# A change to a kernel

A Trainium2 kernel in Tile. Each change is traced through the code before it is run; then its result is given, and at the end why.

## The inputs

From the reference program:

~~~python
D_MODEL = 1024
BATCH = 1
SEQ = 256
DEPTH = 2
CHUNK = 64
QBLOCK = 64
N_EVEN = (DEPTH + 1) // 2
N_ODD = DEPTH // 2
A_HEADS = 8
A_HEAD_DIM = 64
A_WIDTH = A_HEADS * A_HEAD_DIM
IDX_HEADS = 16
IDX_DIM = 64
TOPK_MAX = 256
REL_BUCKETS = 32
REL_MAX_DIST = 128
B_GROUPS = 8
B_GROUP_DIM = 64
B_WIDTH = B_GROUPS * B_GROUP_DIM
B_CHUNK = 128
C_HEADS = 8
C_KEY_DIM = 128
C_VAL_DIM = 128
C_WIDTH = C_HEADS * C_VAL_DIM
D_FF = 2816
CONV_WIDTH = 3
EPS = 1e-6
AB_SPLITS = (A_WIDTH, A_WIDTH, A_WIDTH, IDX_HEADS * IDX_DIM, IDX_DIM, IDX_HEADS, B_WIDTH, B_WIDTH)
AB_IN = sum(AB_SPLITS)
C_SPLITS = (C_HEADS * C_KEY_DIM, C_HEADS * C_KEY_DIM, C_WIDTH, C_WIDTH)
C_IN = sum(C_SPLITS)
F32 = jnp.float32
DEPTH_2 = 1
DELTA_HEAD_DIM = 128
DELTA_WIDTH = D_MODEL // 2
N_DELTA_HEADS = DELTA_WIDTH // DELTA_HEAD_DIM
SHORT_CONV = 5
POOL_WINDOWS = (2, 4, 8, 16)
N_POOL_GROUPS = len(POOL_WINDOWS)
POOL_WIDTH = D_MODEL - DELTA_WIDTH
POOL_GROUP_DIM = POOL_WIDTH // N_POOL_GROUPS
def setup_inputs(seed=0):
    out = dict(first_inputs(seed))
    for name, value in second_inputs(seed + 1).items():
        if name != "x":
            out[name + "_2"] = value
    return out
def setup_inputs(seed=0):
    import zlib
    import numpy as np
    out = dict(_drawn_inputs(seed))
    spreads = {}
    factors = {'ab_b_s': 4.099,
     'norm_mix_w_2': 3.061,
     'head_norm_w_2': 6.738,
     'pool_scale_2': 3.982,
     'norm_ffn_w_2': 4.169,
     'norm_final_w_2': 2.833}
    for name, (base, spread) in spreads.items():
        noise = np.random.default_rng([zlib.crc32(name.encode()), seed]).standard_normal(out[name].shape)
        drawn = base * np.exp(spread * noise) if base else spread * noise
        out[name] = __import__('jax').numpy.asarray(drawn.astype(out[name].dtype))
    for name, factor in factors.items():
        out[name] = (out[name] * factor).astype(out[name].dtype)
    return out
~~~

## The kernel

This version passes the check below. Parts that the changes do not touch are left out, as marked.

~~~python
from contextlib import ExitStack
import numpy as np
import concourse.bass as bass
import concourse.tile as tile
from concourse import mybir
F32 = mybir.dt.float32
F32R = mybir.dt.float32r
U8 = mybir.dt.uint8
AF = mybir.ActivationFunctionType
OP = mybir.AluOpType
AX = mybir.AxisListType
PSUM = bass.MemoryType.PSUM
# ... lines 13 to 51 left out
class Kernel:
    def __init__(self, ctx, tc, I, out, dbg=None, stop=99):
        self.tc, self.nc, self.I, self.out, self.dbg, self.stop = tc, tc.nc, I, out, dbg, stop
# ... lines 55 to 73 left out
    def load(self, tile_ap, src):
        self.nc.sync.dma_start(tile_ap, src)
    def param(self, tile_ap, src):
        self.nc.gpsimd.dma_start(tile_ap, src)
    def row_bc(self, src_row, n, parts=128):
        return bass.AP(tensor=src_row.tensor, offset=src_row.offset, ap=[[0, parts], [1, n]])
    def gains(self, more=1):
        I = self.I
# ... lines 82 to 84 left out
        while len(self.gain_rows) < min(self.gain_at + 1 + more, len(rows)):
# ... lines 86 to 90 left out
    def blk(self, w2, k0, nk, c0, ncol):
        return {"src": w2[k0 * 128:(k0 + nk) * 128, c0:c0 + ncol].rearrange("(k p) c -> p k c", p=128), "nk": nk, "nc": ncol}
    def plan(self):
        I, u = self.I, []
# ... lines 95 to 99 left out
        def rows(w2, c0, order=(0, 2, 4, 6)):
            for k0 in order[::2]:
                b = self.blk(w2, k0, 4, c0, 512)
# ... lines 103 to 144 left out
    def prepare(self):
        b, k0, k1, c0, c1 = self.units[self.pos + len(self.ready)]
# ... lines 147 to 149 left out
        v = b["v"][:, k0:k1, c0:c1]
        h = self.spl.tile([128, 1024], F32R, name="wh")
        l = self.spl.tile([128, 1024], F32R, name="wl")
        hv = h.rearrange("p (k c) -> p k c", k=k1 - k0)
        lv = l.rearrange("p (k c) -> p k c", k=k1 - k0)
        nc.scalar.copy(hv, v)
# ... lines 156 to 162 left out
    def fetch(self, b):
        t = self.rawp.tile([128, 2048], F32, name="w")
        b["v"] = t[:, : b["nk"] * b["nc"]].rearrange("p (k c) -> p k c", k=b["nk"])
        self.load(b["v"], b["src"])
    def take(self, nk, ncol, final=False):
        while len(self.ready) <= (0 if final else self.ahead) and self.pos + len(self.ready) < len(self.units):
# ... lines 169 to 173 left out
    def split_x(self, h, l, src):
        self.nc.scalar.copy(h, src)
        self.nc.vector.tensor_tensor(l, src, h.bitcast(F32), op=OP.subtract)
# ... lines 177 to 197 left out
    def formA(self, ps, x, k0, first, last, final=False):
        wh, wl = self.take(2, 512, final)
        xh, xl = x
        for u, t in ((0, 0), (1, 0), (0, 1), (1, 1)) if final else ((0, 0), (0, 1), (1, 0), (1, 1)):
                k = k0 + u
# ... lines 203 to 277 left out
    def normT(self, g, i=0, between=()):
# ... lines 279 to 284 left out
        for t, q in self.norm(g, xn, i):
# ... lines 286 to 293 left out
            self.nc.scalar.copy(a, pv)
            late.append((a, b, pv))
        while late:
# ... lines 297 to 299 left out
    def out_steps(self, y, segs):
        ps, seen, out = {}, {}, []
        def step(c, k0, i, last):
            if c not in ps:
                ps[c] = [self.acc(), self.acc()]
            self.formA(ps[c], y[k0], i, c not in seen, last, last and len(ps) == 2 and c == segs[-1][0])
# ... lines 306 to 309 left out
        for n, (c, k0) in enumerate(segs):
            final = all(a != c for a, _ in segs[n + 1:])
            for i in (0, 2):
                out.append(lambda c=c, k0=k0, i=i, last=final and i == 2: step(c, k0, i, last))
        return out
    @staticmethod
    def weave(main, side, rest=0):
        n, m, done = len(main), len(side), 0
        for i, f in enumerate(main):
            f()
            want = min(m, m * (i + 1) // (n - rest))
            while done < want:
# ... lines 322 to 341 left out
        nc, I, per = self.nc, self.I, self.per
# ... lines 343 to 352 left out
    def params(self, pool):
        nc, I, per = self.nc, self.I, self.per
# ... lines 355 to 378 left out
        def conv(l):
            p = self.transposes([stage[:, 4 * l + i, :] for i in range(4)])
            nc.scalar.copy(self.cw[l], four(p)[:, :, :44])
# ... lines 382 to 394 left out
        nc, I = self.nc, self.I
# ... lines 396 to 419 left out
    def mixer_ab(self):
        nc, I, sm = self.nc, self.I, self.sm
        with ExitStack() as st:
            sp = st.enter_context(self.tc.tile_pool(name="s1", bufs=1))
# ... lines 424 to 452 left out
            nc.scalar.copy(bs, bt[:8, :384])
# ... lines 454 to 459 left out
            nc.scalar.copy(kiw, p[:80, :S])
# ... lines 461 to 479 left out
            def index_keys_turned():
                p = self.transposes([dup[:, t].rearrange("p d c -> p (d c)") for t in range(2)])
                nc.scalar.copy(ikT, p[:, :S])
            def bias_part(i):
                p = self.tp()
                nc.tensor.matmul(p, self.flip, brev[:, 2 * i:2 * i + 2, :], start=True, stop=True)
                nc.scalar.copy(bias[:, 2 * i:2 * i + 2, :], p.rearrange("p (a c) -> p a c", a=2))
            def spatial(i):
                if i < 2:
                    p = self.transposes([ws[:, 4 * i + j, :] for j in range(4)])
                    nc.scalar.copy(wsT[:, 4 * i:4 * i + 4, :], p.rearrange("p (a c) -> p a c", a=4))
# ... lines 491 to 580 left out
            def turn(t, q):
                if q == 0:
                    pT[t] = b8()
                for kt in range(t + 1):
                    p = self.transposes([pr[t][:, 4 * q + j, kt * 128:(kt + 1) * 128] for j in range(4)])
                    nc.scalar.copy(pT[t].rearrange("p h (k c) -> p k h c", k=2)[:, kt, 4 * q:4 * q + 4, :],
# ... lines 587 to 596 left out
            def v_done(ps):
                for t in range(2):
                    nc.scalar.copy(vt[:, t, :], ps[t])
# ... lines 600 to 637 left out
            held = []
            main = pairs(qT, 0.125) + pairs(kT) + self.formA_steps(x, v_done)
            main += self.formA_steps(x, held.append) + self.formA_steps(x, held.append)
            self.along(main, {
# ... lines 642 to 645 left out
                11: ((expo, 1, range(4, 8)), (turns[0],), (share, 1, 0)), 12: ((turn, 1, 0), (share, 1, 1)),
                13: ((turn, 1, 1), (expo, 0, range(8))), 14: ((share, 0, 0), (share, 0, 1), (turns[1],)),
                15: ((turn, 0, 0), (turns[2],)), 16: ((turn, 0, 1), (values, 1)), 17: ((values, 0), (turns[3],))})
            gv_done(held[0])
            gu_done(held[1])
# ... lines 651 to 657 left out
        nc, I, sm = self.nc, self.I, self.sm
# ... lines 659 to 716 left out
    def mixer_c(self):
        nc, I, sm = self.nc, self.I, self.sm
        with ExitStack() as st:
            sp = st.enter_context(self.tc.tile_pool(name="s3", bufs=1))
# ... lines 721 to 723 left out
            at = sp.tile([128, 8, 2, 128], F32, name="at")
# ... lines 725 to 727 left out
            for t in range(2):
                for c in range(2):
                    nc.scalar.copy(self.half(t, c), self.sums[c][t])
# ... lines 731 to 756 left out
            def i_done(c):
                def f(ps):
                    for t in range(2):
                        nc.scalar.copy(iv[:, t, c * 512:(c + 1) * 512], ps[t])
                return f
            def gate_done(c):
                def f(ps):
                    for t in range(2):
                        gts = gt[:, t, c * 512:(c + 1) * 512]
                        nc.scalar.activation(gts, ps[t], AF.Tanh, scale=0.5)
                        nc.vector.scalar_tensor_tensor(gts, gts, 1.0, ps[t], op0=OP.add, op1=OP.mult)
# ... lines 768 to 827 left out
            def tiles(hp):
# ... lines 829 to 832 left out
                nc.scalar.copy(ax[:, 2 * hp:2 * hp + 2, :], two(p[:, :256]))
# ... lines 834 to 898 left out
    def mixer_d(self):
        nc, I, sm = self.nc, self.I, self.sm
        with ExitStack() as st:
            sp = st.enter_context(self.tc.tile_pool(name="s5", bufs=1))
# ... lines 903 to 939 left out
            def to_tokens(src, dst, t):
                p = self.transposes([src[:, h, t * 128:(t + 1) * 128] for h in range(4)])
                nc.scalar.copy(dst[:, t], four(p))
# ... lines 943 to 949 left out
            def rates(i):
                if i == 0:
                    p = self.mm()
                    self.formB(p[:, :S], x)
                    nc.scalar.copy(abT, p[:16, :S])
# ... lines 955 to 991 left out
            def keys(i):
# ... lines 993 to 1002 left out
                else:
                    t = i - 3
                    p = self.transposes([kt[:, t, h, :] for h in range(4)])
                    nc.scalar.copy(kT[0][:, :, t * 128:(t + 1) * 128], four(p))
# ... lines 1007 to 1046 left out
            def turned(n):
                g = groups[n]
                p = self.transposes([T[g][:, h, :] for h in range(4)])
                nc.scalar.copy(U[g], four(p))
# ... lines 1051 to 1057 left out
            def level(n):
                li, g = 1 + n // 4, groups[n % 4]
                d, t = g
                def first():
                    W1[g] = wk.tile([128, 4, 128], F32, name="W1", bufs=3)
                    nc.scalar.copy(W1[g], four(product(Cn[g], U[g])))
# ... lines 1064 to 1066 left out
                def third():
                    if li < 6:
                        p = self.transposes([U[g][:, h, :] for h in range(4)])
                        nc.scalar.copy(T[g], four(p))
# ... lines 1071 to 1105 left out
            def pool_load(gi):
# ... lines 1107 to 1111 left out
                nc.scalar.copy(buf[:, 16:272], p[:, :S])
                pool[gi] = buf
            def pool_sum(gi):
                buf = pool[gi]
                cur, first, step, i = buf[:, :280], 0, 1, 1
                while step < 2 << gi:
# ... lines 1118 to 1144 left out
            def start(d):
# ... lines 1146 to 1148 left out
                nc.scalar.copy(vn[g], p)
# ... lines 1150 to 1152 left out
            def state(d):
                p = into(self.tp() if d else self.mm(), kd[d, d], vn[d, d])
                st1[d] = t4(wk, "st1")
                (nc.scalar.copy if d else nc.vector.tensor_copy)(st1[d], p)
            def fresh(d):
# ... lines 1158 to 1164 left out
                nc.scalar.copy(vn[o], four(p))
# ... lines 1166 to 1168 left out
                for h in range(4):
                    hc = slice(h * 128, (h + 1) * 128)
                    nc.tensor.matmul(p[:, hc], DT[0, t][:, h, :], vn[0, t][:, h, :], start=True, stop=False)
                    nc.tensor.matmul(p[:, hc], DT[1, t][:, h, :], vn[1, t][:, h, :], start=False, stop=False)
                    nc.tensor.matmul(p[:, hc], qdec[d][:, h, :], st1[d][:, h, :], start=False, stop=True)
                sso = sm.tile([128, 4], F32, name="sso4")
                ov[t] = wk.tile([128, 512], F32, name="ov")
                for h in range(4):
                    nc.scalar.activation(four(ov[t])[:, h, :], four(p)[:, h, :], AF.Square, scale=sc[:, 4 * t + h:4 * t + h + 1],
                                         accum_out=sso[:, h:h + 1])
                r = self.rstd(sso, 1.0 / 128, 4)
                nc.gpsimd.tensor_scalar(r, r, 0.5, None, op0=OP.mult)
                nc.gpsimd.tensor_tensor(r, r, sc[:, 4 * t:4 * t + 4], op=OP.mult)
                for h in range(4):
                    nc.vector.scalar_tensor_tensor(ov[t][:, h * 128:(h + 1) * 128], four(p)[:, h, :], r[:, h:h + 1], ghd,
                                                   op0=OP.mult, op1=OP.mult)
                nc.vector.tensor_tensor(ov[t], ov[t], gz[0][:, t, :], op=OP.mult)
            y = []
            def outputs_turned(t):
                if t == 0:
                    y.extend(self.spl.tile([128, D], F32R, name="xn", bufs=2).rearrange("p (k c) -> p k c", k=4) for _ in range(2))
                p = self.transposes([ov[t][:, h * 128:(h + 1) * 128] for h in range(4)])
                cs = slice(t * 128, (t + 1) * 128)
                self.split_x(y[0][:, :, cs], y[1][:, :, cs], four(p))
            gz = []
            def z_done(ps):
                gz.append(sp.tile([128, 2, 512], F32, name="kT"))
                for t in range(2):
                    nc.scalar.activation(gz[0][:, t, :], ps[t], AF.Tanh, scale=0.5)
                    nc.vector.scalar_tensor_tensor(gz[0][:, t, :], gz[0][:, t, :], 1.0, ps[t], op0=OP.add, op1=OP.mult)
            call = lambda f, *a: lambda: f(*a)
            rates(0)
            self.weave(qkv(4, kT), [call(rates, i) for i in (1, 2, 3)])
            vs, qs = qkv(8, vT), qkv(0, qT)
            column = lambda n: vs[n]()
            for step in (((pool_load, 0), (keys, 0), (keys, 1), (rates, 4)),
                         ((pool_sum, 0), (pool_load, 1), (keys, 2), (decays, 0)),
                         ((pool_mean, 0), (exps, 0), (pool_load, 2), (keys, 3), (keys, 4), (pool_sum, 1), (decays, 1)),
                         ((pool_mean, 1), (exps, 1), (products, 0), (pool_out, 0), (pool_load, 3), (decays, 2), (pool_sum, 2)),
                         ((pool_low, 0), (exps, 2), (pool_mean, 2), (matrix, 0), (pool_out, 1), (column, 0), (decays, 3),
                          (pool_sum, 3)),
                         ((pool_low, 1), (exps, 3), (pool_mean, 3), (matrix, 1), (products, 1), (pool_out, 2), (turned, 0),
                          (column, 1)),
                         ((pool_low, 2), (matrix, 2), (pool_out, 3), (turned, 1), (column, 2)),
                         ((pool_low, 3), (matrix, 3), (turned, 2), (column, 3)),
                         ((column, 4), (turned, 3))):
                for f, n in step:
                    f(n)
            lv = self.pipeline([lambda n=n: level(n) for n in range(24)], (0, 1, 3))
            dense = [lambda: [to_tokens(vT[0], vt, t) for t in range(2)]]
            for n in range(5):
                dense.append(qs[n])
                if n < 4:
                    dense.append(call(late_decays, n))
            self.weave(lv[:24], dense + [call(queries, i) for i in (2, 3, 0, 1)])
            for f in lv[24:]:
                f()
            out = self.out_steps({0: y, 4: yP}, ((0, 4), (1, 4), (0, 0), (1, 0)))
            def experts():
                self.x_stack.close()
                for b, *_ in self.units:
                    if "v" not in b:
                        self.fetch(b)
                raw2 = self.ctx.enter_context(self.tc.tile_pool(name="raw2", bufs=self.RAW2, side="right"))
                self.expert_plan()
                self.slots += [self.rawp] * 2 + [raw2] * self.RAW2
                self.expert_ahead(len(self.slots))
            self.along(self.formA_steps(x, z_done) + out, {
                0: ((start, 0),), 1: ((start, 1),), 2: ((state, 0), (state, 1)), 3: ((fresh, 0), (fresh, 1), (experts,)),
                4: ((outputs, 0),), 5: ((outputs, 1),), 6: ((outputs_turned, 0),), 7: ((outputs_turned, 1),)})
        self.rate_h = None
        self.dump("h6", self.h.rearrange("p a b -> p (a b)"))
    def expert_plan(self):
        wg, wu, wd = [self.I[f"expert_w_{n}_2"][0] for n in ("gate", "up", "down")]
        src = []
        for e in range(NE):
            for w in (wg, wu):
                src += [w[e, k * 128:(k + 1) * 128, :] for k in range(8)]
            v = wd[e].rearrange("(cb j p) c -> j p cb c", cb=4, j=4)
            if e < NE - 1:
# ... lines 1249 to 1259 stand in the diff
            self.blocks.append(v)
# ... lines 1261 to 1267 stand in the diff
        with ExitStack() as st:
            sp = st.enter_context(self.tc.tile_pool(name="s6", bufs=1))
            wk = st.enter_context(self.tc.tile_pool(name="s6w", bufs=2))
            pr = sp.tile([128, 2, NE], F32, name="pr")
            oh = sp.tile([128, 2, NE, CAP], F32, name="oh")
            xgT = sp.tile([128, 8, 512], F32, name="xgT")
            raw3 = st.enter_context(self.tc.tile_pool(name="raw3", bufs=self.RAW3))
            slots += [self.rawp] * 3 + [raw3] * self.RAW3
# ... lines 1276 to 1283 stand in the diff
                for k in range(k0, k0 + 4):
                    nc.tensor.matmul(logits[t][:, :NE], xnT[:, k, t * 128:(t + 1) * 128], rw[:, k, :], start=k == 0,
                                     stop=k == 7)
            def softmax(t):
                p = logits[t][:, :NE]
                nmx = sm.tile([128, 1], F32, name="nmx1")
                nc.vector.tensor_reduce(nmx, p, axis=AX.X, op=OP.max, negate=True)
                den = sm.tile([128, 1], F32, name="den1")
                nc.scalar.activation(pr[:, t, :], p, AF.Exp, bias=nmx, accum_out=den)
                nc.vector.reciprocal(den, den)
                nc.vector.tensor_scalar(pr[:, t, :], pr[:, t, :], den, None, op0=OP.mult)
            for t, q in self.norm(g, [xn[:, t, :] for t in range(2)]):
                if t and q:
                    router(0, 0)
                p = self.transposes([xn[:, t, (4 * q + j) * 128:(4 * q + j + 1) * 128] for j in range(4)])
                nc.scalar.copy(xnT[:, 4 * q:4 * q + 4, t * 128:(t + 1) * 128], p.rearrange("p (j c) -> p j c", j=4))
            router(0, 4)
# ... lines 1301 to 1308 stand in the diff
            wkt, cnt = both[:NE, 0], both[:NE, 1]
            nc.vector.tensor_copy(wkt, p[:NE, :S])
            for _ in range(CAP // 8):
                m8 = sm.tile([NE, 8], F32, name="m8e")
                nc.vector.max(m8, wkt)
                nc.vector.match_replace(wkt, m8, wkt, GONE)
            nc.vector.tensor_scalar(wkt, wkt, GONE, None, op0=OP.is_equal)
            nc.vector.tensor_tensor_scan(cnt, wkt, wkt, 0.0, OP.add, OP.max)
            nc.vector.tensor_tensor(cnt, cnt, wkt, op=OP.mult)
            p = self.transposes([cnt[:, :128], cnt[:, 128:]])
            slot = sm.tile([128, 2, NE], F32, name="slot", bufs=1)
            nc.vector.tensor_copy(slot, p.rearrange("p (t c) -> p t c", t=4)[:, :2, :NE])
            def chosen(e0, e1):
                for t in range(2):
                    n = e1 - e0
                    nc.vector.tensor_tensor(oh[:, t, e0:e1], iot.to_broadcast([128, n, CAP]),
                                            slot[:, t, e0:e1, None].to_broadcast([128, n, CAP]), op=OP.is_equal)
            def gather(k, e0, e1, p):
                for t in range(2):
                    nc.tensor.matmul(p, xn[:, t, k * 128:(k + 1) * 128], oh[:, t, e0:e1].rearrange("p e c -> p (e c)"),
# ... lines 1329 to 1338 stand in the diff
                (nc.scalar.copy if k % 2 else nc.vector.tensor_copy)(xgT[:, k, 128:], p[:, :384])
# ... lines 1340 to 1346 stand in the diff
                    nc.vector.tensor_scalar(rp[:, t], oh[:, t, e:e + 1, :].to_broadcast([128, 4, CAP]), pr[:, t, e:e + 1],
                                            None, op0=OP.mult)
                p = self.transposes([rp[:, t].rearrange("p r c -> p (r c)") for t in range(2)])
                sct = wk.tile([128, 2, 128], F32, name="sct")
                nc.scalar.copy(sct, p[:, :S].rearrange("p (t c) -> p t c", t=2))
                return sct
            acc = []
            def expert(e):
                x = lambda k: xgT[:, k, e * CAP:(e + 1) * CAP]
                pg = []
                hg = wk.tile([128, 512], F32, name="hg", bufs=1)
                for i in range(2):
                    p = self.mm()
                    def project(v, k):
                        for cb in range(4):
                            nc.tensor.matmul(p[32 * cb:32 * cb + 32, :], x(k), v[:, cb * 512:(cb + 1) * 512], start=k == 0,
                                             stop=k == 7)
# ... lines 1364 to 1372 stand in the diff
                            acc.extend([self.acc(), self.acc()] for _ in range(2))
                    if i == 0:
                        nc.scalar.activation(hg, p, AF.Silu)
                    else:
                        nc.vector.tensor_tensor(hg, hg, p, op=OP.mult)
                p = self.transposes([hg[:, j * 128:(j + 1) * 128] for j in range(4)])
                hT = wk.tile([128, 4, 128], F32, name="hT", bufs=1)
                nc.scalar.copy(hT, p.rearrange("p (j c) -> p j c", j=4))
                py = [self.mm(), self.tp()]
                def down(v, j, i, c):
                    h = hT[:, j, i * 32:(i + 1) * 32]
                    nc.tensor.matmul(py[c][32 * i:32 * i + 32, :], h, v, start=j == 0, stop=j == 3)
                def back(c):
                    yv = wk.tile([128, 512], F32, name="yv")
                    (nc.scalar.copy if c else nc.vector.tensor_copy)(yv, py[c])
                    for t in range(2):
                        nc.tensor.matmul(acc[t][c], sct[:, t, :], yv, start=e == 0, stop=e == NE - 1)
                if e < NE - 1:
                    for j in range(4):
                        for i in range(2):
                            block(lambda v: [down(v[:, u, c * 512:(c + 1) * 512], j, 2 * i + u, c)
                                             for c in range(2) for u in range(2)])
                    for c in range(2):
                        back(c)
                else:
                    for c in range(2):
                        for j in range(4):
                            block(lambda v: [down(v[:, i, :], j, i, c) for i in range(4)])
                        back(c)
                        for t in range(2):
                            self.add_h(t, c, acc[t][c])
            for e in range(NE):
                expert(e)
            self.dump("h7", self.h.rearrange("p a b -> p (a b)"))
            fin = [xgT[:, 2 * t:2 * t + 2, :].rearrange("p a b -> p (a b)") for t in range(2)]
            gfin = self.gains()
            for t, q in self.norm(gfin, fin):
                if q == 1:
                    self.load(self.out[0, t * 128:(t + 1) * 128, :], fin[t])
    RAW2, RAW3 = 6, 6
    def run(self):
        self.ctx.enter_context(self.tc.manual_schedule())
        self.ahead = 3
        self.low = self.nc.vector
        self.plan()
        self.setup()
        with ExitStack() as st:
            self.spl = st.enter_context(self.tc.tile_pool(name="spl", bufs=4))
            self.x_stack = st.enter_context(ExitStack())
            self.xtp = self.x_stack.enter_context(self.tc.tile_pool(name="xtp", bufs=1, side="right"))
            self.mixer_ab()
            if self.stop <= 1:
                return
            self.late = st.enter_context(self.tc.tile_pool(name="late", bufs=1))
            self.ffn(0)
            if self.stop <= 2:
                return
            self.mixer_c()
            if self.stop <= 3:
                return
            self.ffn(1)
            if self.stop <= 4:
                return
            self.mixer_d()
            if self.stop <= 5:
                return
        self.moe()
_NAMES = (
    "x", "rel_bias", "hgrn_lb", "mix_norm", "ffn_norm", "final_norm", "ab_w_in", "ab_idx_k_norm", "ab_gmlp_norm",
    "ab_w_s", "ab_b_s", "ab_w_out", "c_w_in", "c_out_norm", "c_w_out", "ffn_w_up", "ffn_conv_w", "ffn_conv_b",
    "ffn_w_down", "norm_mix_w_2", "w_in_2", "conv_w_2", "a_log_fwd_2", "dt_bias_fwd_2", "a_log_bwd_2",
    "dt_bias_bwd_2", "head_norm_w_2", "pool_w_2", "pool_scale_2", "w_out_2", "norm_ffn_w_2", "router_w_2",
    "expert_w_gate_2", "expert_w_up_2", "expert_w_down_2", "norm_final_w_2",
)
def kernel(**inputs):
    import concourse.bacc as bacc
    from concourse.bass_utils import run_bass_kernel_spmd
    nc = bacc.Bacc("TRN2", target_bir_lowering=False, num_devices=1)
    named = {n: np.ascontiguousarray(np.asarray(inputs[n])) for n in _NAMES}
    named.update(constants())
# ... lines 1453 to 1462 left out
~~~

## The check

Each version is built for the chip and then run in the instruction-level simulator with its race detector on. The run must end, and the outputs must be finite and agree with the reference within bounds. A version can fail by a data race, a semaphore race, a deadlock, NaN or inf, wrong values, a read of memory that it has not written, or a refusal by the build. The simulator fills memory that was never written with NaN and refuses most reads of bytes that still belong to an earlier tile. Tile gives a tile its slot at its first write; tiles of one tag take their slots in the order in which the code first writes them, while other ready work may be reordered; a deadlock over slots is found when the kernel is built.

## Change 1, to the kernel above

~~~diff
--- before.py
+++ after.py
@@ -1249,11 +1249,13 @@
                 src += [v[j, :, 2 * i:2 * i + 2, :] for j in range(4) for i in range(2)]
             else:
                 src += [v[j, :, :, c * 512:(c + 1) * 512] for c in range(2) for j in range(4)]
-        self.src, self.slots, self.blocks, self.used, self.held = src, [], [], 0, 0
+        self.src, self.slots, self.blocks, self.used = src, [], [], 0
     def expert_ahead(self, n):
-        while len(self.blocks) < min(n - self.held, len(self.src)):
+        while len(self.blocks) < min(n, len(self.src)):
             src = self.src[len(self.blocks)]
-            v = self.slots[len(self.blocks) % len(self.slots)].tile([128, 2048], F32, name="w")
+            i = len(self.blocks)
+            turn = 4 + self.RAW2 + self.RAW3
+            v = self.slots[i if i < turn else (i - turn) % (turn + 1)].tile([128, 2048], F32, name="w")
             if len(src.shape) == 3:
                 v = v.rearrange("p (a c) -> p a c", a=src.shape[1])
             self.load(v, src)
@@ -1261,7 +1263,7 @@
     def expert_block(self, use):
         use(self.blocks[self.used])
         self.used += 1
-        self.expert_ahead(self.used + len(self.slots))
+        self.expert_ahead(self.used + len(self.slots) - (self.used < 11))
     def moe(self):
         nc, I, sm = self.nc, self.I, self.sm
         slots, ahead, block = self.slots, self.expert_ahead, self.expert_block
@@ -1276,8 +1278,7 @@
             g = self.gains()
             xnT = raw3.tile([128, 2048], F32, name="w").rearrange("p (k c) -> p k c", k=8)
             xn = raw3.tile([128, 2048], F32, name="w").rearrange("p (t c) -> p t c", t=2)
-            self.held = 2
-            ahead(len(slots))
+            ahead(len(slots) - 2)
             rw, iot = self.rw, self.crow[:, None, 64 + S:]
             logits = [self.mm(), self.mm()]
             def router(t, k0):
@@ -1301,8 +1302,7 @@
             router(1, 0)
             softmax(0)
             router(1, 4)
-            self.held = 1
-            ahead(len(slots))
+            ahead(len(slots) - 1)
             softmax(1)
             p = self.transposes([pr[:, 0, :], pr[:, 1, :]])
             both = wk.tile([128, 2, S], F32, name="yv")
@@ -1329,10 +1329,9 @@
                                      start=t == 0, stop=t == 1)
             def gather_first(k0):
                 p = self.acc()
-                for i in range(4):
+                for i in range(2):
                     gather(k0 + i, 0, 4, p[:, i * 128:(i + 1) * 128])
-                for c, f in ((0, nc.vector.tensor_copy), (2, nc.scalar.copy)):
-                    f(xgT[:, k0 + c:k0 + c + 2, :128], p.rearrange("p (k c) -> p k c", k=4)[:, c:c + 2, :])
+                nc.scalar.copy(xgT[:, k0:k0 + 2, :128], p[:, :256].rearrange("p (k c) -> p k c", k=2))
             def gather_rest(k):
                 p = self.acc()
                 gather(k, 4, NE, p[:, :384])
@@ -1340,7 +1339,7 @@
             chosen(0, 4)
             gather_first(0)
             chosen(4, NE)
-            gather_first(4)
+            gather_first(2)
             def scatter_rows(e):
                 rp = wk.tile([128, 2, 4, CAP], F32, name="rp")
                 for t in range(2):
@@ -1364,9 +1363,9 @@
                     for k in range(8):
                         block(lambda v: project(v, k))
                         if e == 0 and i == 0:
+                            if k % 2 and k < 5:
+                                gather_first(k + 3)
                             gather_rest(k)
-                            if k == 7:
-                                self.held = 0
                     if i == 0:
                         sct = scatter_rows(e)
                         if e == 0:
~~~

### Trace

1. Hunks in order.
 - `expert_plan` drops `self.held`.
 - `expert_ahead` counts to `min(n, len(self.src))` and picks the pool by `slots[i if i < turn else (i - turn) % (turn + 1)]`, with turn = 4 + 6 + 6 = 16. It touches tag "w" of rawp, raw2 and raw3.
 - `expert_block` asks for `used + len(slots) - (used < 11)`.
 - `moe` calls `ahead(len(slots) - 2)`, then `ahead(len(slots) - 1)`.
 - `gather_first` does two k's instead of four and evacuates 256 columns with one ScalarE copy.
 - The second call becomes `gather_first(2)`.
 - In the e == 0, i == 0 loop, `gather_first(k + 3)` runs at odd k below 5. The reset of `held` goes.

2. Removed name. `self.held` was set in `expert_plan` and `moe` and read in `expert_ahead`, and all those lines are replaced. The `held` in `mixer_ab` is a local list. No printed reader of the attribute remains.

3. Length of the slot list. `experts` does `self.slots += [self.rawp] * 2 + [raw2] * self.RAW2`, giving 8. `moe` aliases that list and does `slots += [self.rawp] * 3 + [raw3] * self.RAW3`, in place, giving 17. Indices 0-1 are rawp, 2-7 raw2, 8-10 rawp, 11-16 raw3. Can the index leave the list? In `experts`, n = 8 gives i = 0..7 on a list of 8. In `moe`, i = 8..15 index directly, and later the modulus is 17 on a list of 17. No index goes out of bounds.

4. First trips in `moe`. `ahead(15)` emits blocks 8..14: 8-10 rawp, 11-14 raw3. `ahead(16)` emits block 15, where i = 15 is below 16, in raw3. These are the counts that the old code got from held = 2 and held = 1. Six raw3 tiles are then xnT, xn and 11-14, and block 15 is the seventh, needing one slot back.

5. Which slot does block 15 get? `xnT` and `xn` have their `tile()` calls before `ahead(15)`, but a slot comes at the first write, and `norm` and the transposes write them after the DMAs of 11-14. Two readings are worth running. If a freed slot is handed out, xnT's is the one: its last reader, `router(1, 4)`, precedes the call. If the oldest tile's slot is reused, block 15 waits for block 11's matmuls, and the load queue stalls meanwhile. Blocks 0-14 do not depend on the later loads, so project can reach block 11 and the stall ends. Neither reading forms a cycle, and Tile generates the wait.

6. Steady trips. After the first use, used = 1, so n = 1 + 17 - 1 = 17 and block 16 is emitted, in `slots[0]` = rawp. That slot was block 0's, whose project has just been emitted. Old block 16 went to raw3 and had to wait for xn's last `gather_rest`; this one does not. At used = 2, block 17 goes to `slots[1]`. At used = 3, block 18 goes to `slots[2]` = raw2, block 2's pool. At used = 10, n = 26 and block 25 goes to `slots[9]` = rawp, block 9's pool.

7. The turning point. At used = 11 the subtraction ends: n = 28, so blocks 26 and 27 are emitted. Block 26: (26-16) % 17 = 10, rawp, matching block 10, which has been used. Block 27: index 11, raw3. Is a raw3 slot obtainable? raw3 holds 11-15 and xn. xn's last reader is `gather_rest(7)`, emitted at used = 8, so xn's slot is free. Under oldest-first reuse, it waits for block 12, already loaded, hence reachable.

8. Later trips. used = 12 gives block 28, index 12, raw3, with block 11 used. used = 16 gives block 32, index 16, raw3, with block 15 used. used = 17 gives block 33, index 0, rawp, the pool of block 16. Each turn of 17 touches rawp 5, raw2 6 and raw3 6 times in consumption order, so every new block lands on the pool of a consumed one. At the end `min(n, len(self.src))` stops the loads. `self.blocks[self.used]` is always present: blocks run at least 15 ahead until the loads stop.

 The bufs of rawp stand in lines left out. A block still waits only for earlier use, and the set of five rawp entries per turn is unchanged.

9. Content of a block. `src = self.src[len(self.blocks)]` is taken at the same count as `i`, before the append. All tiles are [128, 2048] F32 with the same rearrange, so moving a block to another pool alters no data.

10. `gather_first` shapes. It loops i = 0, 1, writing p[:, 0:128] and p[:, 128:256]. The copy reads `p[:, :256]` as [128, 2, 128] and writes `xgT[:, k0:k0 + 2, :128]`, also [128, 2, 128]. No unwritten PSUM column is read. The Trainium skill's PSUM page lets ScalarE read PSUM fp32; the output is SBUF.

11. Accumulation flags. `gather` issues t = 0 with start and t = 1 with stop, finishing one 128-column group before the next. The second group's start clears bits over the whole bank, per that same page, but the first group is already complete and clearing leaves data intact. The open `project` group lies in `self.mm()`, a different live PSUM tile and so a different bank; inserting a gather between its k steps does not clear its bits.

12. Coverage of xgT. Before the experts, k = 0,1 and 2,3 are written. In the loop k = 1 calls `gather_first(4)`, covering 4,5, and k = 3 calls `gather_first(6)`, covering 6,7. At k = 5 the test `k < 5` is false; otherwise it would index 8. Columns :128 serve experts 0-3. Does expert 0 read k = 4 before it is written? `project(v, 4)` comes in trip 4, after trip 1 wrote 4 and 5. `project(v, 6)` comes after trip 3 wrote 6 and 7. The reads follow the writes in code, so Tile records a true dependency and TensorE waits for the ScalarE copy. Columns 128: still come from `gather_rest(k)` for all eight k's, before expert 4.

13. PSUM turnover. Accumulator tiles used before and inside the loop become 2 + 2 + 8 = 12 instead of 10. Each is evacuated right after its matmuls: gather_first by ScalarE, gather_rest by VectorE or ScalarE. In trip 1, ScalarE gets the copy of gather_first(4), then that of gather_rest(1), matching TensorE's order. A reused tile waits only for an earlier copy, which needs only earlier matmuls. The four held tiles of `acc.extend` are created after trip 7, and all twelve have their readers emitted by then. No cycle arises.

14. Lifetimes of xn and oh. `gather_first(6)` reads xn at trip 3, before the last reader at trip 7, so no raw3 load can overwrite it early: release depends on all accessors. `oh[:, :, 0:4]` is written by `chosen(0, 4)` and only read afterwards.

15. Weighing. The two suspicions with most reach were the slot turn at block 16/27 and the late xgT chunks; both close. The riskiest new access is `project(v, 4)` reading xgT written by `gather_first(4)` one trip group earlier, closed by `if k % 2 and k < 5: gather_first(k + 3)` standing ahead of it in code. Values are computed from the same operands in the same order. The forecast is a pass; the residual doubt is the unseen definition of `self.acc` and the bufs of rawp.

Verdict before the run: it passes the check (chance of passing: 90 in 100).

### Result

The version passed the check.

## Why change 1 passed

A near version deadlocked:

~~~text
DeadlockException: Deadlock detected!
Tile w_9059 (needed by I-9060, InstDMACopy from kernel.py::75) is waiting for a slot of tag 'w' (without tag= or offset=, a tile's tag is its name) of pool 'raw' (bufs=5); all of that tag's slots are held by w_8805, w_8807, w_8819, w_9055, w_9057.
If the tiles on a line above must be live at the same time, raise bufs= for their tag or give some of them another tag.
  line 1457, in kernel: with tile.TileContext(nc) as tc:
~~~

From that version to this one:

~~~diff
--- before.py
+++ after.py
@@ -1255,6 +1255,6 @@
             src = self.src[len(self.blocks)]
             i = len(self.blocks)
-            n1 = len(self.slots) - 1
-            v = self.slots[i if i < n1 else (i - n1) % (n1 + 1)].tile([128, 2048], F32, name="w")
+            turn = 4 + self.RAW2 + self.RAW3
+            v = self.slots[i if i < turn else (i - turn) % (turn + 1)].tile([128, 2048], F32, name="w")
             if len(src.shape) == 3:
                 v = v.rearrange("p (a c) -> p a c", a=src.shape[1])
~~~

The easiest place to break was the pool choice for blocks 0 to 15. When `experts` calls `self.expert_ahead(len(self.slots))` the list has 8 entries; only later does `moe` extend it to 17. `turn = 4 + self.RAW2 + self.RAW3` is 16 at both times, so every block below 16 takes `self.slots[i]`. rawp then gets blocks 0, 1, 8, 9 and 10: five tiles for the `bufs=5` that the message prints.

The near version's `n1 = len(self.slots) - 1` was 7 in `experts`, so block 7 took (7 - 7) % 8 = 0, rawp instead of raw2. Block 10 became rawp's sixth tile. The ids fit: w_8805 and w_8807 would be blocks 0 and 1, w_8819 block 7 (two ids per block), w_9055 and w_9057 blocks 8 and 9, w_9059 block 10.

The likely cycle, which the message does not spell out: block 10 waits for a use of an earlier block; the loads of 11 to 14 stand behind it on the sync queue; `xn` and `xnT`, later tiles of raw3's tag, wait for those; the gathers that feed `project` need `xn`. The deciding rule, one tag's tiles take slots in the code's write order, is Tile's. The old index `len(self.blocks) % len(self.slots)` also gave block 7 raw2.

On a chip. No chip run of this version is shown, and a pass in the simulator leaves that open.

The trace in hindsight. The forecast was right. Step 3 decided it: indices 0 to 7 go straight to a list of 8, then 8 to 15 directly to the list of 17. The trace never added blocks 0, 1, 8, 9 and 10 against rawp's capacity; step 8 left that to unprinted lines, and the message now gives 5. The pass settles the doubt about those slots and about `self.acc` in this build. Which raw3 slot block 15 took in step 5 stays open.

To carry over. When a block-to-pool index depends on a list's length, evaluate it at each length the list has when blocks are issued, and count each pool's tiles before the first release against its bufs.
